# A change to a kernel

A Trainium2 kernel in Tile for eight cores. Each change is traced through the code before it is run; then its result is given, and at the end why.

## The inputs

From the reference program:

~~~python
D_MODEL = 1024
BATCH = 1
SEQ = 512
DEPTH = 1
CONV_DIM = 1024
CONV_WIDTH = 3
DIFF_HEADS = 8
DIFF_HEAD_DIM = 64
DIFF_V_DIM = 2 * DIFF_HEAD_DIM
Q_BLOCK = 128
N_BUCKETS = 32
MAX_DISTANCE = 128
MEM_LEN = 256
CROSS_HEADS = 4
CROSS_HEAD_DIM = D_MODEL // CROSS_HEADS
PEER_HEADS = 8
N_KEYS = 128
N_EXPERTS = N_KEYS * N_KEYS
PEER_TOPK = 16
PEER_DK = 256
PEER_DK_HALF = PEER_DK // 2
PEER_CHUNK = 128
IN_SPLITS = [CONV_DIM, CONV_DIM, CONV_DIM,
             DIFF_HEADS * 2 * DIFF_HEAD_DIM,
             DIFF_HEADS * 2 * DIFF_HEAD_DIM,
             DIFF_HEADS * DIFF_V_DIM,
             D_MODEL, D_MODEL]
IN_COLS = sum(IN_SPLITS)
kernel_name = "hybrid_conv_diffattn_peer_block"
~~~

The reference program's inputs, by name, type and shape, before any split over the cores:

~~~text
x: bfloat16 [1, 512, 1024]
mem: bfloat16 [1, 256, 1024]
norm_mix_g: bfloat16 [1, 1024]
w_in: bfloat16 [1, 1024, 8192]
conv_w: bfloat16 [1, 3, 1024]
w_conv_out: bfloat16 [1, 1024, 1024]
lambda_q1: bfloat16 [1, 64]
lambda_k1: bfloat16 [1, 64]
lambda_q2: bfloat16 [1, 64]
lambda_k2: bfloat16 [1, 64]
subln_g: bfloat16 [1, 128]
w_attn_out: bfloat16 [1, 1024, 1024]
w_mix_out: bfloat16 [1, 1024, 1024]
rel_bias: bfloat16 [32, 8]
norm_cross_g: bfloat16 [1, 1024]
norm_mem_g: bfloat16 [1, 1024]
w_cq: bfloat16 [1, 1024, 1024]
w_ckv: bfloat16 [1, 1024, 2048]
w_co: bfloat16 [1, 1024, 1024]
norm_ffn_g: bfloat16 [1, 1024]
w_pq: bfloat16 [1, 1024, 2048]
sub_keys: bfloat16 [1, 2, 8, 128, 128]
peer_u: bfloat16 [1, 16384, 1024]
peer_v: bfloat16 [1, 16384, 1024]
final_g: bfloat16 [1024]
~~~

## The kernel

This version passes the check below. Parts that the changes do not touch are left out, as marked.

~~~python
import math
import numpy as np
import concourse.bass as bass
from concourse import mybir
BF = mybir.dt.bfloat16
F16 = mybir.dt.float16
F32 = mybir.dt.float32
U16 = mybir.dt.uint16
I32 = mybir.dt.int32
AF = mybir.ActivationFunctionType
ALU = mybir.AluOpType
AX = mybir.AxisListType
ALL = ("core_a", "core_b", "hbm")
GROUPS = [list(range(8))]
def input_shard_spec():
    return {
        "peer_u": (None, ALL, None),
        "peer_v": (None, ALL, None),
        "rel_bias": (None, ALL),
    }
def _bucket_table():
    d = np.arange(-127, 256)
# ... lines 23 to 28 left out
    for m in range(383):
        if d[m] >= 0:
            oh[b[m], m] += 1.0
            oh[31, m] -= 1.0
        else:
            oh[32, m] = -1e30
    return oh
def kernel(tc, ins, outs):
# ... lines 37 to 41 left out
    def act(o, i, f, **k):
        return nc.scalar.activation(o, i, f, **k)
    def tt(o, a, b, op, e=None):
        return (e or nc.vector).tensor_tensor(o, a, b, op)
    def stt(o, a, s, b, op0, op1, **k):
        return nc.vector.scalar_tensor_tensor(o, a, s, b, op0, op1, **k)
    def ts(o, a, s1, s2, op0, op1=None, e=None, **k):
        if op1 is None:
            return (e or nc.vector).tensor_scalar(o, a, s1, None, op0, **k)
        return (e or nc.vector).tensor_scalar(o, a, s1, s2, op0, op1, **k)
    mm = nc.tensor.matmul
    ident_np = nc.inline_tensor(np.eye(128, dtype=np.float32), name="c_ident")
    oh_np = nc.inline_tensor(_bucket_table(), name="c_oh")
    iota_np = nc.inline_tensor(np.tile(np.repeat(np.arange(128, dtype=np.float16), 16), (128, 1)), name="c_iota")
    slots = []
    for a in range(16):
        nb = 16 if a == 0 else 8 if a == 1 else 5 if a < 4 else 3 if a < 8 else 1
        slots += [(a, b) for b in range(nb)]
    NS = len(slots)
    slotid_np = nc.inline_tensor(np.tile(np.arange(NS, dtype=np.float32), (128, 1)), name="c_slot")
    fscr = nc.dram_tensor("fscr", [1, 384], F32)
    with tc.sbuf_pool(name="P", bufs=1) as P, tc.sbuf_pool(name="W", bufs=8) as W, tc.psum_pool(
        name="ps", bufs=1
    ) as PS:
        def pmm(shape=(128, 512), dt=F32, n="mm"):
            return PS.tile(list(shape), dt, name="mm", tag="mm", bufs=5)
        def ptp(shape, dt):
            return PS.tile(list(shape), dt, name="tp", tag="tp", bufs=2)
        def psm(shape, dt=F32):
            return PS.tile(list(shape), dt, name="sm", tag="sm", bufs=1)
        def w16(shape, dt=BF, n="w16"):
            return W.tile(list(shape), dt, name=n, tag="w16")
        pa_cm = tc.sbuf_pool(name="A", bufs=1)
        A = pa_cm.__enter__()
        def t2(shape, dt, n):
            return A.tile(list(shape), dt, name=n, tag="t2", bufs=6)
        ms_cm = tc.manual_schedule()
        ms_cm.__enter__()
        def gated(ins, dep):
            if dep is not None:
                tc.add_manual_dep(
                    ins.ins,
                    dep.ins.name,
                    mybir.DependencyInfo(mybir.DependencyClass.Sync, mybir.DependencyReason.DATA),
                    reason="load order",
                )
        warm = A.tile([128, 256], BF, name="warm")
        nc.vector.memset(warm[:], 0.0)
        wps = pmm((128, 256))
        for _ in range(14):
            mm(wps[:], warm[:, 0:128], warm[:], start=True, stop=True)
        identf = P.tile([128, 128], F32, name="identf")
        nc.gpsimd.dma_start(out=identf[:], in_=ident_np[:, :])
        gv0 = A.tile([8, 128], BF, name="gv0")
        nc.gpsimd.dma_start(out=gv0[:], in_=ins["norm_mix_g"][0].rearrange("(k p) -> k p", p=128))
        rb = A.tile([33, 1], BF, name="rb")
        nc.vector.memset(rb[:], 1.0)
        nc.gpsimd.dma_start(out=rb[0:32, :], in_=ins["rel_bias"][:, :])
        ohm = A.tile([33, 383], F32, name="ohm")
        nc.gpsimd.dma_start(out=ohm[:], in_=oh_np[:, :])
        xn = [t2([128, 1024], BF, "xn") for _ in range(4)]
        for h in (slice(0, 512), slice(512, 1024)):
            for tb in range(4):
                e = nc.sync if tb < 2 else nc.scalar
                e.dma_start(out=xn[tb][:, h], in_=ins["x"][0, tb * 128 : tb * 128 + 128, h])
        nc.scalar.preload_act_table_set("natural_log_exp_and_others")
        vecs = A.tile([48, 128], BF, name="vecs")
        nc.vector.memset(vecs[:], 0.0)
        for r, n in ((1, "norm_cross_g"), (2, "norm_mem_g"), (3, "norm_ffn_g")):
            nc.gpsimd.dma_start(out=vecs[r * 8 : r * 8 + 8, :], in_=ins[n][0].rearrange("(k p) -> k p", p=128))
        nc.gpsimd.dma_start(out=vecs[32:40, :], in_=ins["final_g"].rearrange("(k p) -> k p", p=128))
        nc.gpsimd.dma_start(out=vecs[40:41, :], in_=ins["subln_g"][:, :])
        for r, n in enumerate(["lambda_q1", "lambda_k1", "lambda_q2", "lambda_k2"]):
            nc.gpsimd.dma_start(out=vecs[44 + r : 45 + r, 0:64], in_=ins[n][:, :])
        onesf = P.tile([128, 128], F32, name="onesf")
        nc.vector.memset(onesf[:], 1.0)
        onesh = P.tile([128, 128], F16, name="onesh")
        nc.vector.memset(onesh[:], 1.0)
        onesb = P.tile([128, 128], BF, name="onesb")
        nc.vector.memset(onesb[:], 1.0)
        epst = P.tile([128, 3], F32, name="epst")
# ... lines 123 to 125 left out
        identb = P.tile([128, 128], BF, name="identb")
        identh = P.tile([128, 128], F16, name="identh")
        nc.vector.tensor_copy(identb[:], identf[:])
        nc.vector.tensor_copy(identh[:], identf[:])
        rbf = A.tile([33, 1], F32, name="rbf")
        nc.vector.tensor_copy(rbf[:], rb[:])
        w_in = w16([128, 8, 8, 128], n="w_in")
        wiv = ins["w_in"][0].rearrange("(k p) (s c) -> p s k c", p=128, s=8)
        def load_in(*ss):
            for s in ss:
                nc.sync.dma_start(out=w_in[:, s], in_=wiv[:, s, :, bass.ds(col0, 128)])
        load_in(3, 4, 5, 1, 2)
        frow = A.tile([1, 383], F32, name="frow")
        hank = A.tile([128, 256], F32, name="hank")
        memw = w16([128, 8192], n="memw")
        xhl = w16([128, 2, 8, 512], F16, n="xhl")
        xhi, xlo = xhl[:, 0], xhl[:, 1]
        def bias_row():
            fps = psm([1, 383])
            mm(fps[:], rbf[:], ohm[:], start=True, stop=True)
            nc.vector.tensor_copy(frow[:], fps[:])
        def rstd_of(o, ss, n, eps):
            act(o, ss, AF.Ln, scale=1.0 / n, bias=epst[:, eps : eps + 1])
            act(o, o, AF.Exp, scale=-0.5)
        vt = P.tile([128, 48], F32, name="vt")
        gm1 = P.tile([128, 8], F32, name="gm1")
        tpv = ptp([128, 8], BF)
        nc.tensor.transpose(tpv[:], gv0[:], identb[0:8, 0:8])
        nc.vector.tensor_copy(gm1[:], tpv[:])
        def proj(s, p=None, lo=True, hi=True):
            p = p or pmm()
            for part, on in ((xhi, hi), (xlo, lo)):
                if on:
                    for k in range(8):
                        mm(
                            p[:],
                            w_in[:, s, k],
                            part[:, k],
                            start=(part is xhi and k == 0),
                            stop=(k == 7 and (part is xlo or not lo)),
                        )
            return p
        ssx = A.tile([128, 4], F32, name="ssx")
        rx = A.tile([128, 4], F32, name="rx")
        R = A.tile([128, 512], F32, name="R")
        R8 = A.tile([128, 512], F32, name="R8")
        R2 = A.tile([128, 512], F32, name="R2")
        def xsq(tb):
            jq = t2([128, 1024], BF, "jq")
            act(jq[:], xn[tb][:], AF.Square, accum_out=ssx[:, tb : tb + 1])
        pq_, pk_ = pmm(), pmm()
        tps_ = {}
        def x_t(k):
            tps_[k] = tp = (ptp, ptp, pmm, pmm)[k % 4]((128, 512), BF)
            for tb in range(4):
                nc.tensor.transpose(tp[:, tb * 128 : tb * 128 + 128], xn[tb][:, k * 128 : k * 128 + 128], identb[:])
        def x_hl(k):
            tp = tps_[k]
            act(xhi[:, k], tp[:], AF.Copy, scale=gm1[:, k : k + 1])
            stt(xlo[:, k], tp[:], gm1[:, k : k + 1], xhi[:, k], ALU.mult, ALU.subtract)
        def qk_hi(p, s_, k):
            mm(p[:], w_in[:, s_, k], xhi[:, k], start=(k == 0), stop=False)
        for k in range(4):
            x_t(k)
            x_hl(k)
        bias_row()
        for k in range(4, 8):
            x_t(k)
            x_hl(k)
            qk_hi(pq_, 3, 2 * k - 8)
            qk_hi(pq_, 3, 2 * k - 7)
        for k in range(8):
            qk_hi(pk_, 4, k)
        nc.sync.dma_start(out=fscr[:, 0:383], in_=frow[:])
        load_in(0)
        nc.sync.dma_start(out=hank[:], in_=bass.AP(fscr[:, :].tensor, 0, [[1, 128], [1, 256]]))
        load_in(6, 7)
        nc.sync.dma_start(out=vecs[41:44, :], in_=ins["conv_w"][0, :, bass.ds(col0, 128)])
        memh = memw[:].bitcast(F16)
        mn = memw[:, 0:2048].rearrange("p (k c) -> p k c", k=2)
        wkv = memw[:, 2048:4096].rearrange("p (s k c) -> p s k c", s=2, k=8)
        mT = memw[:, 4096:6144].rearrange("p (k m) -> p k m", k=8)
        wgf = memw[:, 4096:6144].bitcast(F32).rearrange("p (k c) -> p k c", k=8)
        wgk = memh[:, 6144:7168].rearrange("p (k c) -> p k c", k=8)
        wgv = memh[:, 7168:8192].rearrange("p (k c) -> p k c", k=8)
        wgl = memh[:, 2048:3072].rearrange("p (k c) -> p k c", k=8)
        nc.sync.dma_start(out=mn, in_=ins["mem"][0].rearrange("(k p) c -> p k c", p=128))
        wkvv = ins["w_ckv"][0].rearrange("(k p) (s c) -> p s k c", p=128, s=2)
        for s in range(2):
            nc.sync.dma_start(out=wkv[:, s], in_=wkvv[:, s, :, bass.ds(col0, 128)])
        xo = A.tile([64, 1024], BF, name="xo")
        nc.sync.dma_start(out=xo[:], in_=ins["x"][0, bass.ds(tok0, 64), :])
        keysn = P.tile([128, 2, 128], BF, name="keysn")
        def neww():
            return w16([128, 8, 1024])
        def loadw(t, name, ks=range(0, 8, 2), dep=None, c0=0):
            v = ins[name][0].rearrange("(k p) c -> p k c", p=128)
            for k in ks:
                gated(nc.sync.dma_start(out=t[:, k : k + 2], in_=v[:, k : k + 2, c0 : c0 + 1024]), dep)
        wconv, wattn, wmix, wcq = (neww() for _ in range(4))
        loadw(wconv, "w_conv_out")
        loadw(wattn, "w_attn_out")
        loadw(wmix, "w_mix_out")
        uview = ins["peer_u"][0].rearrange("(i p) d -> p i d", p=128)
        uns = []
        def uload(n, dep=None):
            for _ in range(n):
                un = P.tile([128, 1024], BF, name="un", bufs=4)
                gated(nc.sync.dma_start(out=un[:], in_=uview[:, len(uns), :]), dep)
                uns.append(un[:])
        kr = w16([128, 8192], F16)
        kva = kr[:, 0:6144].rearrange("p (r f) -> p r f", r=8)
        for tb in range(4):
            xsq(tb)
        rstd_of(rx[:], ssx[:], 1024, 0)
        proj(3, pq_, hi=False)
        proj(4, pk_, hi=False)
        rps = psm([128, 512])
        for tb in range(4):
            dgh = A.tile([128, 128], F16, name="dgh", bufs=4)
            dgl = A.tile([128, 128], F16, name="dgl", bufs=4)
            ts(dgh[:], identf[:], rx[:, tb : tb + 1], None, ALU.mult)
            stt(dgl[:], identf[:], rx[:, tb : tb + 1], dgh[:], ALU.mult, ALU.subtract)
            for part, first in ((dgh, True), (dgl, False)):
                mm(rps[:, tb * 128 : tb * 128 + 128], onesh[:], part[:], start=first, stop=not first)
        vv = A.tile([128, 4, 128], F16, name="vv")
        pv_ = pmm((128, 4, 128))
        for tb in range(4):
            for k in range(8):
                mm(pv_[:, tb], xhi[:, k, tb * 128 : tb * 128 + 128], w_in[:, 5, k], start=(k == 0), stop=(k == 7))
        act(R8[:], rps[:], AF.Copy, scale=0.125)
        act(R[:], rps[:], AF.Copy)
        act(R2[:], R[:], AF.Square)
        def hilo(p, r, n):
            f = t2([128, 512], F32, n)
            hi = A.tile([128, 512], F16, name=n + "h")
            lo = A.tile([128, 512], F16, name=n + "l")
            tt(f[:], p[:], r[:], ALU.mult)
            act(hi[:], f[:], AF.Copy)
            tt(lo[:], f[:], hi[:], ALU.subtract)
            return hi, lo
        qh, ql = hilo(pq_, R8, "q")
        kh, kl = hilo(pk_, R, "k")
        for tb in range(4):
            act(vv[:, tb], pv_[:, tb], AF.Copy, scale=rx[:, tb : tb + 1])
        tpv = ptp([128, 48], BF)
        nc.tensor.transpose(tpv[:], vecs[:], identb[0:48, 0:48])
        nc.vector.tensor_copy(vt[:], tpv[:])
        gmix, gcr, gmem, gffn, gfin = (vt[:, 8 * i : 8 * i + 8] for i in range(5))
        subg = P.tile([128, 1], F32, name="subg")
        ts(subg[:], vt[:, 40:41], 0.8, None, ALU.mult)
        lp = P.tile([128, 2], F32, name="lp")
        tt(lp[:, 0:1], vt[:, 44:45], vt[:, 45:46], ALU.mult)
        tt(lp[:, 1:2], vt[:, 46:47], vt[:, 47:48], ALU.mult)
        le = P.tile([128, 2], F32, name="le")
        nlam = P.tile([128, 1], F32, name="nlam")
        def lam():
            lps = psm([128, 2])
            mm(lps[:], onesf[:], lp[:], start=True, stop=True)
            act(le[:], lps[:], AF.Exp)
            tt(nlam[:], le[:, 1:2], le[:, 0:1], ALU.subtract)
            ts(nlam[:], nlam[:], -0.2, None, ALU.add)
        DD = A.tile([128, 256], F32, name="DD")
        nc.vector.tensor_copy(DD[:], hank[:, ::-1])
        snz = P.tile([128, 8, 2, 64], F16, name="snz")
        sng = P.tile([128, 8, 2, 64], F32, name="sng")
        oT = P.tile([128, 512], F16, name="oT")
        rz_ = P.tile([128, 8, 2, 64], F16, name="rz_")
        ro = P.tile([128, 8, 64], F16, name="ro")
        rg = P.tile([128, 8, 2, 64], F32, name="rg")
        def send(cc_, sem, dst, src, pat, kind="rearrange"):
            inc = cc_.remote_dma_broadcast_einops(dst, src, remote_sem=sem, **{kind: pat})
            cc_.wait_inc(sem, inc, acquire=[dst])
        marks = P.tile([1, 8], F32, name="marks")
        nmark = [0]
        def mark():
            nmark[0] += 1
            return nc.gpsimd.memset(marks[:, nmark[0] - 1 : nmark[0]], 0.0)
        ab = {}
        def att_s(i):
            w = (i + 1) * 128
            S = [pmm((128, 512)) for _ in range(2)]
            qs = slice(i * 128, i * 128 + 128)
            nm = A.tile([128, 2], F32, name="nm", bufs=2)
            d = min(w, 256)
            for n, (a, b) in enumerate(((qh, kh), (qh, kl), (ql, kh))):
                for c in range(2):
                    cs = slice(c * 64, c * 64 + 64)
                    mm(S[c][:, 0:w], a[cs, qs], b[cs, 0:w], start=(n == 0), stop=(n == 2))
            ab[i] = S, nm, w, d
        def att_e(i):
            S, nm, w, d = ab[i]
            for c in range(2):
                tt(S[c][:, w - d : w], S[c][:, w - d : w], DD[:, 256 - d :], ALU.add)
            for c in range(2):
                nc.vector.tensor_reduce(nm[:, c : c + 1], S[c][:, 0:w], AX.X, ALU.max, negate=True)
            pe = A.tile([128, 2, 512], F16, name="pe", bufs=2)
            z = A.tile([128, 2], F32, name="z", bufs=2)
            for c in range(2):
                act(pe[:, c, 0:w], S[c][:, 0:w], AF.Exp, bias=nm[:, c : c + 1], accum_out=z[:, c : c + 1])
            ab[i] = pe, z, w
        def att_a(i):
            pe, z, w = ab[i]
            rz = A.tile([128, 3], F32, name="rz", bufs=2)
            nc.vector.reciprocal(rz[:, 0:2], z[:])
            stt(rz[:, 2:3], z[:, 0:1], rz[:, 1:2], nlam[:], ALU.mult, ALU.mult)
            at = A.tile([128, 512], F16, name="at", bufs=2)
            stt(at[:, 0:w], pe[:, 1, 0:w], rz[:, 2:3], pe[:, 0, 0:w], ALU.mult, ALU.add)
            ab[i] = (at, rz)
        def att_p(i):
            at, rz = ab[i]
            tp = ptp([128, 4, 128], F16)
            for j in range(i + 1):
                nc.tensor.transpose(tp[:, j], at[:, j * 128 : j * 128 + 128], identh[:])
            aT = A.tile([128, 4, 128], F16, name="aT", bufs=2)
            act(aT[:, 0 : i + 1], tp[:, 0 : i + 1], AF.Copy)
            ab[i] = (aT, rz)
        def att_v(i):
            aT, rz = ab[i]
            po = psm([128, 128])
            for j in range(i + 1):
                mm(po[:], aT[:, j], vv[:, j], start=(j == 0), stop=(j == i))
            sso = A.tile([128, 1], F32, name="sso", bufs=2)
            jk = A.tile([128, 128], F32, name="jk", bufs=2)
            act(jk[:], po[:], AF.Square, scale=rz[:, 0:1], accum_out=sso[:])
            rstd_of(sso[:], sso[:], 128, 1)
            ab[i] = po, sso, rz
        def att_n(i):
            po, sso, rz = ab[i]
            on = A.tile([128, 128], F16, name="on", bufs=2)
            ts(on[:], po[:], sso[:], rz[:, 0:1], ALU.mult, ALU.mult)
            ab[i] = on
        def att_t(i):
            tp = ptp([128, 128], F16)
            nc.tensor.transpose(tp[:], ab[i][:], identh[:])
            return act(oT[:, i * 128 : i * 128 + 128], tp[:], AF.Copy, scale=subg[:])
        def bl(t):
            return t[:, 0:512].rearrange("p (s t) -> p s t", s=8)
        ssm = A.tile([128, 2], F32, name="ssm")
        rm = A.tile([128, 2], F32, name="rm")
        kvs = P.tile([128, 3, 256], F16, name="kvs")
        Rm = A.tile([128, 256], F32, name="Rm")
        def mem_sq(tb):
            act(t2([128, 1024], BF, "jq")[:], mn[:, tb], AF.Square, accum_out=ssm[:, tb : tb + 1])
        dgm = []
        def mem_rstd():
            rstd_of(rm[:], ssm[:], 1024, 0)
        def mem_dg():
            for tb in range(2):
                dg = A.tile([128, 128], F32, name="dg", bufs=2)
                ts(dg[:], identf[:], rm[:, tb : tb + 1], None, ALU.mult)
                dgm.append(dg)
        def mem_stats():
            rps = psm([128, 256])
            for tb in range(2):
                mm(rps[:, tb * 128 : tb * 128 + 128], onesf[:], dgm[tb][:], start=True, stop=True)
            act(Rm[:], rps[:], AF.Copy)
        def mem_w():
            gb = gmem.unsqueeze(2).to_broadcast([128, 8, 128])
            tt(wgf, wkv[:, 0], gb, ALU.mult, nc.gpsimd)
            nc.gpsimd.tensor_copy(wgk, wgf)
            tt(wgl, wgf, wgk, ALU.subtract, nc.gpsimd)
            tt(wgv, wkv[:, 1], gb, ALU.mult, nc.gpsimd)
        def mem_t(k, e=None):
            tp = ptp([128, 2, 256], BF)
            for j in range(2):
                for tb in range(2):
                    nc.tensor.transpose(
                        tp[:, j, tb * 128 : tb * 128 + 128], mn[:, tb, (k + j) * 128 : (k + j) * 128 + 128], identb[:]
                    )
            if e == "act":
                act(mT[:, k : k + 2], tp[:], AF.Copy)
            else:
                nc.vector.tensor_copy(mT[:, k : k + 2], tp[:])
        def mem_k():
            p = pmm((128, 256))
            for k in range(8):
                mm(p[:], wgk[:, k], mT[:, k], start=(k == 0), stop=False)
                mm(p[:], wgl[:, k], mT[:, k], start=False, stop=(k == 7))
            kf = A.tile([128, 256], F32, name="kf")
            tt(kf[:], p[:], Rm[:], ALU.mult)
            act(kvs[:, 0], kf[:], AF.Copy)
            tt(kvs[:, 1], kf[:], kvs[:, 0], ALU.subtract)
        def mem_v():
            p = pmm((128, 2, 128))
            for mt in range(2):
                ms = slice(mt * 128, mt * 128 + 128)
                for k in range(8):
                    mm(p[:, mt], mT[:, k, ms], wgv[:, k], start=(k == 0), stop=(k == 7))
            for mt in range(2):
                act(kvs[:, 2, mt * 128 : mt * 128 + 128], p[:, mt], AF.Copy, scale=rm[:, mt : mt + 1])
        def half(p, s_, part, ks=range(8), last=False):
            for k in ks:
                mm(p[:], w_in[:, s_, k], part[:, k], start=(part is xhi and k == 0), stop=(last and k == 7))
        gts = [t2([128, 512], F32, "gt") for _ in range(2)]
        def gate(g, p):
            tt(gts[g][:], p[:], R[:], ALU.mult)
            ts(gts[g][:], gts[g][:], -80.0, None, ALU.max)
        def gate2(g):
            act(gts[g][:], gts[g][:], AF.Exp, scale=-1.0)
        def gate3(g):
            act(gts[g][:], gts[g][:], AF.Ln, bias=onesf[:, 0:1])
            act(sng[:, :, g, :], bl(gts[g]), AF.Exp, scale=-1.0)
        p = pmm()
        half(p, 1, xhi)
        half(p, 1, xlo, range(0, 4))
        att_s(0)
        lam()
        mem_w()
        half(p, 1, xlo, range(4, 8), True)
        att_e(0)
        mem_sq(0)
        att_a(0)
        cc = t2([128, 512], F32, "cc")
        tt(cc[:], p[:], R2[:], ALU.mult)
        p = pmm()
        half(p, 2, xhi)
        att_s(1)
        att_e(1)
        half(p, 2, xlo, last=True)
        att_p(0)
        mem_sq(1)
        u = A.tile([128, 514], F32, name="u")
        nc.gpsimd.memset(u[:, 0:2], 0.0)
        tt(u[:, 2:514], p[:], cc[:], ALU.mult)
        cv = t2([128, 512], F32, "cv")
        act(cv[:], u[:, 2:514], AF.Copy, scale=vt[:, 43:44])
        att_s(2)
        att_v(0)
        att_a(1)
        att_e(2)
        p = pmm()
        half(p, 0, xhi)
        att_p(1)
        stt(cv[:], u[:, 1:513], vt[:, 42:43], cv[:], ALU.mult, ALU.add)
        stt(cv[:], u[:, 0:512], vt[:, 41:42], cv[:], ALU.mult, ALU.add)
        att_n(0)
        att_s(3)
        half(p, 0, xlo, last=True)
        att_v(1)
        att_a(2)
        att_e(3)
        att_t(0)
        mem_rstd()
        tt(cv[:], cv[:], R[:], ALU.mult)
        zz = t2([128, 512], F32, "zz")
        tt(zz[:], p[:], cv[:], ALU.mult)
        att_p(2)
        act(snz[:, :, 0, :], bl(zz), AF.Copy)
        att_n(1)
        att_a(3)
        mem_dg()
        g1 = tt(snz[:, :, 1, :], bl(zz), snz[:, :, 0, :], ALU.subtract)
        cx = tc.collective(replica_groups=GROUPS, shared_outs=[rz_[:], ro[:], rg[:], kva], sems=4)
        cc_ = cx.__enter__()
        sz, so, sg_, sk = cc_.sems
        send(cc_, sz, rz_[:].rearrange("p r i t -> p r (i t)"), snz[:].rearrange("p r i t -> p r (i t)"), "R p S f -> S p R f")
        loadw(wcq, "w_cq", (0, 2), mark())
        p6, p7 = pmm(), pmm()
        half(p6, 6, xhi, last=True)
        half(p7, 7, xhi, range(0, 4))
        att_v(2)
        att_t(1)
        half(p7, 7, xhi, range(4, 6))
        att_p(3)
        att_n(2)
        mem_t(0)
        att_v(3)
        gate(0, p6)
        half(p7, 7, xhi, range(6, 8), last=True)
        att_t(2)
        att_n(3)
        mem_t(2)
        gate2(0)
        att_t(3)
        send(cc_, so, ro[:], oT[:].rearrange("p (s t) -> p s t", s=8), "R p S f -> S p R f")
        loadw(wcq, "w_cq", (4, 6), mark())
        gate(1, p7)
        mem_t(4)
        mem_t(6)
        gate2(1)
        H0, H1 = range(0, 4), range(4, 8)
        def seg(ps, w, part, ks, first, last, cts=range(8)):
            pair = isinstance(ps, list)
            for ct in cts:
                o = ps[ct // 4][:, ct % 4] if pair else ps[:, ct]
                for j, k in enumerate(ks):
                    mm(
                        o,
                        w[:, k, ct * 128 : ct * 128 + 128],
                        part[:, k],
                        start=(first and j == 0 and ct % (4 if pair else 8) == 0),
                        stop=(last and j == len(ks) - 1 and ct % (4 if pair else 8) == (3 if pair else 7)),
                    )
        def ppair():
            return [pmm((128, 4, 64)) for _ in range(2)]
        py = pmm((128, 8, 64))
        seg(py, wconv, rz_[:, :, 0], H0, True, False)
        gate3(0)
        gate3(1)
        send(cc_, sg_, rg[:].rearrange("p r i t -> p r (i t)"), sng[:].rearrange("p r i t -> p r (i t)"), "R p S f -> S p R f")
        uload(4, mark())
        mem_stats()
        seg(py, wconv, rz_[:, :, 0], H1, False, False)
        seg(py, wconv, rz_[:, :, 1], H0, False, False)
        mem_k()
        mem_v()
        send(cc_, sk, kva, kvs[:].rearrange("p i m -> p (i m)"), "R p f -> S p R f", "repeat")
        g1 = mark()
        cx.__exit__(None, None, None)
        tp = ptp([128, 8, 64], BF)
        for k in range(8):
            nc.tensor.transpose(tp[:, k], xo[:, k * 128 : k * 128 + 128], identb[0:64, 0:64])
        xoT = P.tile([128, 8, 64], BF, name="xoT")
        act(xoT[:], tp[:], AF.Copy)
        seg(py, wconv, rz_[:, :, 1], H1, False, True)
        pa_cm.__exit__(None, None, None)
        C_cm = tc.sbuf_pool(name="C", bufs=1, reuse_waits="tile")
        C = C_cm.__enter__()
        def c2(n, dt=F32, shape=(128, 8, 64)):
            return C.tile(list(shape), dt, name=n, tag="c2", bufs=4)
        def c1(n, dt=F16, shape=(128, 8, 64)):
            return C.tile(list(shape), dt, name=n, tag="c1", bufs=7)
        wco, una = neww(), neww()
        wpq = C.tile([128, 8, 256], BF, name="wpq")
# ... lines 551 to 562 left out
        hfa = C.tile([128, 8, 8, 64], F16, name="hfa")
        hx = tc.collective(replica_groups=GROUPS, shared_outs=[hfa[:]], sems=1)
        hc_ = hx.__enter__()
        UT = [w16([128, 8, 8, 128]), w16([128, 8, 8, 128])]
        udone = [0]
        def utr(n, e=None, alloc=None, more=False, later=None):
            for _ in range(n):
                i = udone[0]
                if i == 16:
                    return
                udone[0] += 1
                tp = (alloc or (pmm if more and i % 5 > 1 else ptp))((128, 8, 128), BF)
                for k in range(8):
                    nc.tensor.transpose(tp[:, k], uns[i][:, k * 128 : k * 128 + 128], identb[:])
                if later is not None:
                    later.append((UT[i // 8][:, i % 8], tp))
                elif e == "act" or (e is None and i % 2):
                    act(UT[i // 8][:, i % 8], tp[:], AF.Copy)
                else:
                    nc.vector.tensor_copy(UT[i // 8][:, i % 8], tp[:])
        def lin2(ps, w, hi, lo, first=True, mid=None):
            if lo is not None:
                seg(ps, w, hi, H0, first, False)
                seg(ps, w, hi, H1, False, False)
                if mid:
                    mid()
                hi, first = lo, False
            seg(ps, w, hi, range(8), first, True, H0)
            seg(ps, w, hi, range(8), first, True, H1)
        def b8(v, n=8):
            return v.unsqueeze(1).to_broadcast([128, n, 64])
        def b64(v):
            return v.unsqueeze(2).to_broadcast([128, v.shape[1], 64])
        def halves():
            return (slice(0, 4), slice(4, 8))
        def split(f, n, outh=None):
            hi = c1(n + "h")
            lo = c1(n + "l")
            return hi, lo
        def sqsum(px):
            sq = c1("sq", BF)
            for h in halves():
                act(sq[:, h], px[h.start // 4][:], AF.Square)
            def mid():
                ss = psm([128, 64])
                for k in range(8):
                    mm(ss[:], onesb[:], sq[:, k], start=(k == 0), stop=(k == 7))
                mid.ss = ss
            return mid
# ... lines 612 to 622 left out
        for h in halves():
            tt(m1[:, h], m1[:, h], m2[:, h], ALU.add)
            tt(mgl[:, h], m1[:, h], mgh[:, h], ALU.subtract)
        px1 = ppair()
        for h in halves():
            mm(px1[h.start // 4][:], identb[:], xoT[:, h], start=True, stop=False)
        lin2(px1, wmix, mgh, mgl, first=False)
        hcf = c2("hcf")
        hch = c1("hch")
# ... lines 632 to 634 left out
        for h in halves():
            tt(hcf[:, h], px1[h.start // 4][:], b64(gcr[:, h]), ALU.mult)
            tt(hcl[:, h], hcf[:, h], hch[:, h], ALU.subtract)
        mid = sqsum(px1)
        utr(1, "act")
        x1h = c1("x1h")
        x1l = c1("x1l")
        for h in halves():
            act(x1h[:, h], px1[h.start // 4][:], AF.Copy)
        for h in halves():
            tt(x1l[:, h], px1[h.start // 4][:], x1h[:, h], ALU.subtract)
        rc = C.tile([128, 64], F32, name="rc")
        def mid_c():
            mid()
            act(rc[:], mid.ss[:], AF.Ln, scale=1.0 / 1024, bias=epst[:, 0:1])
            act(rc[:], rc[:], AF.Exp, scale=-0.5, bias=epst[:, 2:3])
        pcq = ppair()
        lin2(pcq, wcq, hch, hcl, mid=mid_c)
# ... lines 653 to 657 left out
        for h in halves():
            tt(cqf[:, h], pcq[h.start // 4][:], b8(rc[:], 4), ALU.mult)
            tt(cql[:, h], cqf[:, h], cqh[:, h], ALU.subtract)
        utr(1, "act")
        Sx = [pmm((128, 256)), pmm((128, 256))]
        ex = c2("ex", F32, (128, 2, 256))
        pxn = c1("pxn", F16, (128, 2, 256))
# ... lines 665 to 679 left out
        nmx = C.tile([128, 2], F32, name="nmx")
        zx = C.tile([128, 2], F32, name="zx")
        for hl in range(2):
            nc.vector.tensor_reduce(nmx[:, hl : hl + 1], Sx[hl][:], AX.X, ALU.max, negate=True)
            act(ex[:, hl], Sx[hl][:], AF.Exp, bias=nmx[:, hl : hl + 1], accum_out=zx[:, hl : hl + 1])
        for hl in range(2):
            nc.vector.reciprocal(zx[:, hl : hl + 1], zx[:, hl : hl + 1])
            ts(pxn[:, hl], ex[:, hl], zx[:, hl : hl + 1], None, ALU.mult)
        coT = c1("coT")
        pT = c1("pT", F16, (128, 2, 2, 128))
        def xpt(hl):
            tp = ptp([128, 2, 128], F16)
            for mt in range(2):
                nc.tensor.transpose(tp[:, mt], pxn[:, hl, mt * 128 : mt * 128 + 128], identh[:])
            act(pT[:, hl], tp[:], AF.Copy)
        pcos = []
        def xpv(hl):
            if not pcos:
                pcos.append(pmm((128, 8, 64)))
            pco = pcos[0]
            for hp in range(2):
                for dt in range(2):
                    kt = 4 * hl + 2 * hp + dt
                    for mt in range(2):
                        mm(
# ... lines 705 to 711 left out
        keysT = C.tile([128, 2, 128], BF, name="keysT")
        for h in halves():
            mm(px2[h.start // 4][:], identh[:], x1h[:, h], start=True, stop=False)
            mm(px2[h.start // 4][:], identh[:], x1l[:, h], start=False, stop=False)
        late = []
        utr(1, alloc=psm, later=late)
        utr(1, alloc=pmm, later=late)
        xpt(0)
        xpt(1)
        act(late[0][0], late[0][1][:], AF.Copy)
        nc.vector.tensor_copy(late[1][0], late[1][1][:])
        xpv(0)
        utr(1, "act")
        xpv(1)
        uload(4)
        seg(px2, wco, coT, H0, False, False)
        seg(px2, wco, coT, H1, False, True)
        xg = c2("xg")
        mid = sqsum(px2)
        for h in halves():
            tt(xg[:, h], px2[h.start // 4][:], b64(gffn[:, h]), ALU.mult)
        tp = ptp([128, 2, 128], BF)
        for c in range(2):
            nc.tensor.transpose(tp[:, c], keysn[:, c], identb[:])
        nc.vector.tensor_copy(keysT[:], tp[:])
        x2s = P.tile([128, 8, 64], F32, name="x2s")
        hfh = c1("hfh")
        rf = C.tile([128, 64], F32, name="rf")
# ... lines 740 to 749 left out
        for h in halves():
            act(x2s[:, h], px2[h.start // 4][:], AF.Copy)
        utr(16, more=True)
        actt = w16([128, 16, 512])
        qf = C.tile([128, 4, 2, 128], F16, name="qf")
        sc = C.tile([128, 8, 128], F32, name="sc")
        def query(q):
            p = pmm((128, 2, 128))
            for c in range(2):
                for k in range(8):
                    mm(
                        p[:, c],
                        wpq[:, k, c * 128 : c * 128 + 128],
                        hfa[:, :, k, q * 16 : q * 16 + 16],
                        start=(k == 0),
                        stop=(k == 7),
                    )
            return act(qf[:, q], p[:], AF.Copy)
        def scores(q):
            p = psm((128, 2, 128))
            for c in range(2):
                mm(p[:, c], qf[:, q, c], keysT[:, c], start=True, stop=True)
            act(sc[:, 2 * q : 2 * q + 2], p[:], AF.Copy)
        v16 = C.tile([128, 8, 16], F32, name="v16")
        i16 = C.tile([128, 8, 16], U16, name="i16")
        def top_keys(g0):
            gs = (g0, g0 + 1)
            s2 = [C.tile([128, 128], F32, name="s2", bufs=4) for _ in gs]
            for g in gs:
                nc.vector.max(v16[:, g, 0:8], sc[:, g])
            for n, g in enumerate(gs):
                nc.vector.match_replace(s2[n][:], v16[:, g, 0:8], sc[:, g], -3.0e38)
            for n, g in enumerate(gs):
                nc.vector.max(v16[:, g, 8:16], s2[n][:])
            for n, g in enumerate(gs):
                nc.vector.max_index(i16[:, g, 0:8], v16[:, g, 0:8], sc[:, g])
                nc.vector.max_index(i16[:, g, 8:16], v16[:, g, 8:16], s2[n][:])
        last_act = [None]
        def umm(lo, hi):
            for i in range(lo, hi):
                p = pmm((128, 4, 8, 16))
                for k in range(8):
                    mm(
                        p[:],
                        UT[i // 8][:, i % 8, k],
                        hfa[:, :, k, :].rearrange("p r (q t) -> p q r t", q=4),
                        start=(k == 0),
                        stop=(k == 7),
                    )
                last_act[0] = act(actt[:, i], p[:].rearrange("p q r t -> p (q r t)"), AF.Gelu)
        v4 = v16[:].rearrange("p (h c) k -> p h c k", c=2)
        i4 = C.tile([128, 4, 2, 16], F32, name="i4")
        cand = C.tile([128, 4, NS], F32, name="cand")
        ce = C.tile([128, 4, NS], F32, name="ce")
        tsv = C.tile([128, 4, 16], F32, name="tsv")
        tci = C.tile([128, 4, 16], U16, name="tci")
        sg = C.tile([128, 4, 16], F32, name="sg")
        ebase = C.tile([128, 16], F32, name="ebase")
        nc.vector.memset(ebase[:], math.e)
        tcf = C.tile([128, 4, 16], F32, name="tcf")
        sel = C.tile([128, 4, 16], F32, name="sel")
        zs = C.tile([128, 4], F32, name="zs")
        selh = C.tile([128, 4, 16, 3], F16, name="selh")
        seli = C.tile([128, 4, 3, 16], I32, name="seli")
        selr = C.tile([64, 8, 48], F16, name="selr")
        selT = C.tile([128, 3, 64], F16, name="selT")
        def top_pairs(pr, mid=None):
            qs = slice(pr * 2, pr * 2 + 2)
            nc.vector.tensor_copy(i4[:, qs], i16[:].rearrange("p (h c) k -> p h c k", c=2)[:, qs])
            ts(i4[:, qs, 0], i4[:, qs, 0], 128.0, None, ALU.mult)
            off = 0
            for a0, na, nb in ((0, 1, 16), (1, 1, 8), (2, 2, 5), (4, 4, 3), (8, 8, 1)):
                def sl(t):
                    return t[:, qs, off : off + na * nb].rearrange("p h (a b) -> p h a b", b=nb)
                def av(t):
                    return t[:, qs, 0, a0 : a0 + na].unsqueeze(3).to_broadcast([128, 2, na, nb])
                def bv(t):
                    return t[:, qs, 1, 0:nb].unsqueeze(2).to_broadcast([128, 2, na, nb])
# ... lines 828 to 831 left out
            s3 = {h: C.tile([128, NS], F32, name="s3", bufs=2) for h in hs}
# ... lines 833 to 838 left out
            for h in hs:
                nc.vector.max_index(tci[:, h, 0:8], tsv[:, h, 0:8], cand[:, h])
                nc.vector.max_index(tci[:, h, 8:16], tsv[:, h, 8:16], s3[h][:])
            tt(sg[:, qs], tsv[:, qs], tsv[:, qs, 0:1].to_broadcast([128, 2, 16]), ALU.subtract)
            tt(sg[:, qs], ebase[:].unsqueeze(1).to_broadcast([128, 2, 16]), sg[:, qs], ALU.pow, nc.gpsimd)
            nc.vector.tensor_copy(tcf[:, qs], tci[:, qs])
            for h in hs:
                if mid and h == hs[1]:
                    mid()
                for k in range(16):
                    jk2 = C.tile([128, NS], F32, name="jk2", bufs=6)
# ... lines 850 to 868 left out
        def sel_send(pr):
            send(
                gc_,
                gc_.sems[4 + pr],
                selr[pr * 32 : pr * 32 + 32],
                selh[:, 2 * pr : 2 * pr + 2].rearrange("p q k j -> p q (k j)"),
                "R (S t) q f -> S (q t) R f",
            )
        def sel_t(pr):
            ps_ = slice(pr * 32, pr * 32 + 32)
            tps = ptp([128, 3, 32], F16)
            sv = selr[:].rearrange("p r (k j) -> p (r k) j", j=3)
            for j in range(3):
                nc.tensor.transpose(tps[:, j], sv[ps_, :, j], identh[ps_, ps_])
            act(selT[:, :, ps_], tps[:], AF.Copy)
# ... lines 884 to 887 left out
        def onehots(q):
            o = ohb[:, q % 2]
            qs = slice(q * 16, q * 16 + 16)
            for j in range(2):
                tt(o[:, j], iota[:], selT[:, j, qs].unsqueeze(1).to_broadcast([128, 128, 16]), ALU.is_equal)
            tt(o[:, 0], o[:, 0], selT[:, 2, qs].unsqueeze(1).to_broadcast([128, 128, 16]), ALU.mult)
        def gmm(q):
            o = ohb[:, q % 2]
            for t0, n, al in ((0, 4, ptp), (4, 4, ptp), (8, 4, pmm), (12, 4, pmm)):
                pg = al((128, n, 128), F32)
                for r in range(n):
                    t = t0 + r
                    mm(pg[:, r], o[:, 1, :, t], o[:, 0, :, t], start=True, stop=True)
                act(
                    Gown[:, q].rearrange("p c i t -> p (c i) t")[:, :, t0 : t0 + n],
                    pg[:].rearrange("p q e -> p e q"),
                    AF.Copy,
                )
        def wmul(q, i0=0, i1=16):
            a3 = actt[:, i0:i1, q * 128 : q * 128 + 128].rearrange("p i (r t) -> p i r t", r=8)
            tt(a3, a3, Grecv[:, q, :, i0:i1].rearrange("p r i t -> p i r t"), ALU.mult)
        def vmm(q, half, mid=None):
            for d0 in range(half * 4, half * 4 + 4, 2):
                p = pmm((128, 2, 128))
# ... lines 912 to 925 left out
        def gsend(q, cc_=None, sem=None):
            send(
                cc_ or gc_,
                sem or gc_.sems[q],
                Grecv[:, q].rearrange("p r i t -> p r (i t)"),
                Gown[:, q].rearrange("p c i t -> p c (i t)"),
                "R p S f -> S p R f",
            )
        gq = query(0)
        slot = C.tile([128, NS], F32, name="slot")
        nc.sync.dma_start(out=slot[:], in_=slotid_np[:, :])
        iota = C.tile([128, 128, 16], F16, name="iota")
# ... lines 938 to 940 left out
        for half in range(2):
# ... lines 942 to 984 left out
        def ysend(q):
            send(yc, yc.sems[q], yw[:, 1, q], yw[:, 0, q], "R p S f -> S p R f")
# ... lines 987 to 990 left out
        def fin_a(q):
            qs = slice(q * 16, q * 16 + 16)
            py = psm([128, 8, 16])
            mm(py[:], identf[:], x2s[:, :, qs], start=True, stop=False)
            for r in range(8):
                mm(py[:], identb[:], yw[:, 1, q, r], start=False, stop=(r == 7))
            sq = C.tile([128, 8, 16], BF, name="sqf", bufs=2)
            act(sq[:], py[:], AF.Square)
            xf = C.tile([128, 8, 16], F16, name="xf", bufs=2)
            tt(xf[:], py[:], gfin.unsqueeze(2).to_broadcast([128, 8, 16]), ALU.mult)
            fs[q] = sq, xf
        xall = c2("xall", F32, (128, 8, 48))
        def fin_r(q):
            qs = slice(q * 16, q * 16 + 16)
            yr = c2("yr", F32, (128, 128))
            nc.vector.tensor_reduce(yr[:], yw[:, 1, q].rearrange("p r f -> p f r"), AX.X, ALU.add)
            tt(xall[:, :, qs], yr[:].rearrange("p (k t) -> p k t", k=8), x2s[:, :, qs], ALU.add)
        def fin_x(q, n):
            qs = slice(q * 16, q * 16 + n)
            sq = c1("sq0", BF, (128, 8, n))
            act(sq[:], xall[:, :, qs], AF.Square)
            xf = c1("xf0", F16, (128, 8, n))
            tt(xf[:], xall[:, :, qs], gfin.unsqueeze(2).to_broadcast([128, 8, n]), ALU.mult)
            fs[q] = sq, xf
        def fin_b(q, n=16):
# ... lines 1016 to 1020 left out
            r = C.tile([n, 1], F32, name="rfin%d" % q)
# ... lines 1022 to 1029 left out
        def fin_o(dst, q, n, dep=None):
            gated(nc.sync.dma_start(out=dst, in_=fa[q * 32 : q * 32 + n]), dep)
# ... lines 1032 to 1058 left out
~~~

## The check

Each version is built for the chip and then run in the instruction-level simulator with its race detector on. The run must end, and the outputs must be finite and agree with the reference within bounds. A version can fail by a data race, a semaphore race, a deadlock, NaN or inf, wrong values, a read of memory that it has not written, or a refusal by the build. The simulator fills memory that was never written with NaN and refuses most reads of bytes that still belong to an earlier tile. Tile gives a tile its slot at its first write; tiles of one tag take their slots in the order in which the code first writes them, while other ready work may be reordered; a deadlock over slots is found when the kernel is built.

## Change 1, to the kernel above

~~~diff
--- before.py
+++ after.py
@@ -3,6 +3,7 @@
 import concourse.bass as bass
 from concourse import mybir
 BF = mybir.dt.bfloat16
+F32R = mybir.dt.float32r
 F16 = mybir.dt.float16
 F32 = mybir.dt.float32
 U16 = mybir.dt.uint16
@@ -138,8 +139,14 @@
         frow = A.tile([1, 383], F32, name="frow")
         hank = A.tile([128, 256], F32, name="hank")
         memw = w16([128, 8192], n="memw")
-        xhl = w16([128, 2, 8, 512], F16, n="xhl")
-        xhi, xlo = xhl[:, 0], xhl[:, 1]
+        xr = w16([128, 8, 512], F32R, n="xr")
+        w32 = w16([128, 4, 8, 128], F32R, n="w32")
+        wslot = {3: 0, 4: 1, 5: 2, 1: 3, 2: 0, 0: 1, 6: 2, 7: 3}
+        def wcast(s_, e):
+            if e is nc.scalar:
+                act(w32[:, wslot[s_]], w_in[:, s_], AF.Copy)
+            else:
+                e.tensor_copy(w32[:, wslot[s_]], w_in[:, s_])
         def bias_row():
             fps = psm([1, 383])
             mm(fps[:], rbf[:], ohm[:], start=True, stop=True)
@@ -152,19 +159,6 @@
         tpv = ptp([128, 8], BF)
         nc.tensor.transpose(tpv[:], gv0[:], identb[0:8, 0:8])
         nc.vector.tensor_copy(gm1[:], tpv[:])
-        def proj(s, p=None, lo=True, hi=True):
-            p = p or pmm()
-            for part, on in ((xhi, hi), (xlo, lo)):
-                if on:
-                    for k in range(8):
-                        mm(
-                            p[:],
-                            w_in[:, s, k],
-                            part[:, k],
-                            start=(part is xhi and k == 0),
-                            stop=(k == 7 and (part is xlo or not lo)),
-                        )
-            return p
         ssx = A.tile([128, 4], F32, name="ssx")
         rx = A.tile([128, 4], F32, name="rx")
         R = A.tile([128, 512], F32, name="R")
@@ -181,25 +175,32 @@
                 nc.tensor.transpose(tp[:, tb * 128 : tb * 128 + 128], xn[tb][:, k * 128 : k * 128 + 128], identb[:])
         def x_hl(k):
             tp = tps_[k]
-            act(xhi[:, k], tp[:], AF.Copy, scale=gm1[:, k : k + 1])
-            stt(xlo[:, k], tp[:], gm1[:, k : k + 1], xhi[:, k], ALU.mult, ALU.subtract)
-        def qk_hi(p, s_, k):
-            mm(p[:], w_in[:, s_, k], xhi[:, k], start=(k == 0), stop=False)
+            if k % 2:
+                ts(xr[:, k], tp[:], gm1[:, k : k + 1], None, ALU.mult)
+            else:
+                act(xr[:, k], tp[:], AF.Copy, scale=gm1[:, k : k + 1])
+        def half(p, s_, ks=range(8)):
+            for k in ks:
+                mm(p[:], w32[:, wslot[s_], k], xr[:, k], start=(k == 0), stop=(k == 7))
         for k in range(4):
             x_t(k)
             x_hl(k)
         bias_row()
+        wcast(3, nc.vector)
+        wcast(5, nc.gpsimd)
         for k in range(4, 8):
             x_t(k)
             x_hl(k)
-            qk_hi(pq_, 3, 2 * k - 8)
-            qk_hi(pq_, 3, 2 * k - 7)
-        for k in range(8):
-            qk_hi(pk_, 4, k)
+            half(pq_, 3, range(2 * k - 8, 2 * k - 6))
+        wcast(4, nc.vector)
+        half(pk_, 4)
+        wcast(1, nc.gpsimd)
+        wcast(2, nc.gpsimd)
         nc.sync.dma_start(out=fscr[:, 0:383], in_=frow[:])
         load_in(0)
         nc.sync.dma_start(out=hank[:], in_=bass.AP(fscr[:, :].tensor, 0, [[1, 128], [1, 256]]))
         load_in(6, 7)
+        wcast(0, nc.gpsimd)
         nc.sync.dma_start(out=vecs[41:44, :], in_=ins["conv_w"][0, :, bass.ds(col0, 128)])
         memh = memw[:].bitcast(F16)
         mn = memw[:, 0:2048].rearrange("p (k c) -> p k c", k=2)
@@ -233,13 +234,13 @@
                 un = P.tile([128, 1024], BF, name="un", bufs=4)
                 gated(nc.sync.dma_start(out=un[:], in_=uview[:, len(uns), :]), dep)
                 uns.append(un[:])
-        kr = w16([128, 8192], F16)
+        kr = w16([128, 8192], F16, n="kr")
         kva = kr[:, 0:6144].rearrange("p (r f) -> p r f", r=8)
         for tb in range(4):
             xsq(tb)
         rstd_of(rx[:], ssx[:], 1024, 0)
-        proj(3, pq_, hi=False)
-        proj(4, pk_, hi=False)
+        pv_ = pmm()
+        half(pv_, 5)
         rps = psm([128, 512])
         for tb in range(4):
             dgh = A.tile([128, 128], F16, name="dgh", bufs=4)
@@ -249,10 +250,6 @@
             for part, first in ((dgh, True), (dgl, False)):
                 mm(rps[:, tb * 128 : tb * 128 + 128], onesh[:], part[:], start=first, stop=not first)
         vv = A.tile([128, 4, 128], F16, name="vv")
-        pv_ = pmm((128, 4, 128))
-        for tb in range(4):
-            for k in range(8):
-                mm(pv_[:, tb], xhi[:, k, tb * 128 : tb * 128 + 128], w_in[:, 5, k], start=(k == 0), stop=(k == 7))
         act(R8[:], rps[:], AF.Copy, scale=0.125)
         act(R[:], rps[:], AF.Copy)
         act(R2[:], R[:], AF.Square)
@@ -266,8 +263,13 @@
             return hi, lo
         qh, ql = hilo(pq_, R8, "q")
         kh, kl = hilo(pk_, R, "k")
-        for tb in range(4):
-            act(vv[:, tb], pv_[:, tb], AF.Copy, scale=rx[:, tb : tb + 1])
+        vT = t2([128, 512], F16, "vT")
+        tt(vT[:], pv_[:], R[:], ALU.mult)
+        def v_t():
+            tp = ptp([128, 4, 128], F16)
+            for tb in range(4):
+                nc.tensor.transpose(tp[:, tb], vT[:, tb * 128 : tb * 128 + 128], identh[:])
+            act(vv[:], tp[:], AF.Copy)
         tpv = ptp([128, 48], BF)
         nc.tensor.transpose(tpv[:], vecs[:], identb[0:48, 0:48])
         nc.vector.tensor_copy(vt[:], tpv[:])
@@ -414,9 +416,6 @@
                     mm(p[:, mt], mT[:, k, ms], wgv[:, k], start=(k == 0), stop=(k == 7))
             for mt in range(2):
                 act(kvs[:, 2, mt * 128 : mt * 128 + 128], p[:, mt], AF.Copy, scale=rm[:, mt : mt + 1])
-        def half(p, s_, part, ks=range(8), last=False):
-            for k in ks:
-                mm(p[:], w_in[:, s_, k], part[:, k], start=(part is xhi and k == 0), stop=(last and k == 7))
         gts = [t2([128, 512], F32, "gt") for _ in range(2)]
         def gate(g, p):
             tt(gts[g][:], p[:], R[:], ALU.mult)
@@ -427,72 +426,71 @@
             act(gts[g][:], gts[g][:], AF.Ln, bias=onesf[:, 0:1])
             act(sng[:, :, g, :], bl(gts[g]), AF.Exp, scale=-1.0)
         p = pmm()
-        half(p, 1, xhi)
-        half(p, 1, xlo, range(0, 4))
+        half(p, 1)
         att_s(0)
         lam()
+        wcast(6, nc.scalar)
         mem_w()
-        half(p, 1, xlo, range(4, 8), True)
         att_e(0)
-        mem_sq(0)
+        v_t()
         att_a(0)
         cc = t2([128, 512], F32, "cc")
         tt(cc[:], p[:], R2[:], ALU.mult)
         p = pmm()
-        half(p, 2, xhi)
+        half(p, 2)
         att_s(1)
         att_e(1)
-        half(p, 2, xlo, last=True)
         att_p(0)
-        mem_sq(1)
         u = A.tile([128, 514], F32, name="u")
         nc.gpsimd.memset(u[:, 0:2], 0.0)
         tt(u[:, 2:514], p[:], cc[:], ALU.mult)
         cv = t2([128, 512], F32, "cv")
         act(cv[:], u[:, 2:514], AF.Copy, scale=vt[:, 43:44])
+        p = pmm()
+        half(p, 0)
         att_s(2)
         att_v(0)
         att_a(1)
         att_e(2)
-        p = pmm()
-        half(p, 0, xhi)
         att_p(1)
         stt(cv[:], u[:, 1:513], vt[:, 42:43], cv[:], ALU.mult, ALU.add)
         stt(cv[:], u[:, 0:512], vt[:, 41:42], cv[:], ALU.mult, ALU.add)
-        att_n(0)
-        att_s(3)
-        half(p, 0, xlo, last=True)
-        att_v(1)
-        att_a(2)
-        att_e(3)
-        att_t(0)
-        mem_rstd()
         tt(cv[:], cv[:], R[:], ALU.mult)
         zz = t2([128, 512], F32, "zz")
         tt(zz[:], p[:], cv[:], ALU.mult)
-        att_p(2)
         act(snz[:, :, 0, :], bl(zz), AF.Copy)
-        att_n(1)
-        att_a(3)
-        mem_dg()
+        wcast(7, nc.scalar)
+        att_n(0)
+        att_s(3)
         g1 = tt(snz[:, :, 1, :], bl(zz), snz[:, :, 0, :], ALU.subtract)
         cx = tc.collective(replica_groups=GROUPS, shared_outs=[rz_[:], ro[:], rg[:], kva], sems=4)
         cc_ = cx.__enter__()
         sz, so, sg_, sk = cc_.sems
         send(cc_, sz, rz_[:].rearrange("p r i t -> p r (i t)"), snz[:].rearrange("p r i t -> p r (i t)"), "R p S f -> S p R f")
         loadw(wcq, "w_cq", (0, 2), mark())
+        att_v(1)
+        att_a(2)
+        att_e(3)
+        att_t(0)
+        att_p(2)
+        mem_sq(0)
+        mem_sq(1)
+        mem_rstd()
+        att_n(1)
+        att_a(3)
+        mem_dg()
         p6, p7 = pmm(), pmm()
-        half(p6, 6, xhi, last=True)
-        half(p7, 7, xhi, range(0, 4))
+        half(p6, 6)
+        half(p7, 7, range(0, 4))
         att_v(2)
         att_t(1)
-        half(p7, 7, xhi, range(4, 6))
+        half(p7, 7, range(4, 6))
         att_p(3)
         att_n(2)
         mem_t(0)
         att_v(3)
         gate(0, p6)
-        half(p7, 7, xhi, range(6, 8), last=True)
+        half(p7, 7, range(6, 8))
         att_t(2)
         att_n(3)
         mem_t(2)
~~~

### Trace

1. Hunks in order.
 - Adds `F32R`.
 - Replaces `xhl` by `xr` and `w32` (tag "w16", pool W, bufs=8) and adds `wslot` and `wcast`.
 - Removes `proj`.
 - `x_hl` writes `xr`. `half` moves up and reads `w32` and `xr`. Casts of 3, 5, 4, 1, 2 and 0 are added.
 - `kr` gets a name.
 - `pv_` becomes a [128, 512] projection. `vT` (tag "t2") and `v_t` (tag "tp") are new.
 - The late `half` is removed.
 - The attention, conv and memory sequence is reordered: `half(p, 0)` before `att_s(2)`, the collective before `att_v(1)`, and casts of 6 and 7 on ScalarE.

2. Sizes. `xr` is 8·512·4 = 16384 bytes per partition. `w32` is 4·8·128·4 = 16384 bytes. `w_in` is 8·8·128·2 = 16384 bytes. The slot of the tag does not grow, so pool W does not grow.

3. Are there enough "w16" slots? Tiles now live early: `w_in`, `xr`, `w32`, `memw`, `wconv`, `wattn`, `wmix`, `wcq`, `kr`. That is nine for eight slots, one more than before. First writes run `w_in`, `xr` (`x_hl(0)`), `w32` (`wcast(3, ...)`), `memw` (load of `mn`), `wconv`, `wattn`, `wmix`: seven. The eighth and ninth are `wcq` and `kr`, in whichever order the collective places them.
 The ninth needs a tile to end. The last reader of `w_in` is `wcast(7, nc.scalar)`, since `half` now reads `w32` only. That line stands before `cx = tc.collective(...)`, so before both `loadw(wcq, ...)` and the send into `kva`. It waits only for `load_in(6, 7)`, which is earlier on the sync queue, and for the matmuls of section 1. No cycle closes through the slot.

4. Can a peer write `kva` while this core still reads `w_in`? If `kr` takes that slot, the peer needs this core's readiness. `kva` is in `shared_outs`, and the collective is entered after the last `w_in` reader in code. The Trainium skill does not say how readiness is signalled. Tile is what derives release dependencies for the slot, and `hfa` is likewise a shared output, in a pool that reuses memory. No printed line lets the send go ahead of the release; a small doubt remains.

5. Later "w16" tiles. `wco` and `una` formerly took over the slots of `w_in` and `xhl`, both ending at the last half of section 7. Now `xr` and `w32` end there and serve them. `UT` and `actt` follow `memw`, `wconv` and the rest as before. The balance is the same.

6. `w32` slots by hand. The casts go 3→0, 5→2, 4→1, 1→3, 2→0, 0→1, 6→2, 7→3.
 - Cast 2 overwrites slot 0 after `half(pq_, 3, ...)` has been emitted through k=7.
 - Cast 0 overwrites slot 1 after `half(pk_, 4)`.
 - Cast 6 overwrites slot 2 after `half(pv_, 5)`.
 - Cast 7 overwrites slot 3 after the only `half(p, 1)`.
 Readers then find 1 in slot 3, 2 in 0, 0 in 1, 6 in 2 and 7 in 3. Each overwrite follows the old reader in code, so Tile records the WAR.

7. Are the source weights there? `load_in(3, 4, 5, 1, 2)` precedes all five early casts. `load_in(0)` and `load_in(6, 7)` precede `wcast(0, nc.gpsimd)`. Sections 6 and 7 are cast later still.

8. Is `xr` written before its use? At k=4, `half(pq_, 3, range(0, 2))` reads chunks 0 and 1. At k=5 it reads 2 and 3. At k=7 it reads 6 and 7, and `x_hl(7)` comes just before. Start falls at k=0 and stop at k=7. The transposes in between go to other tiles, hence other banks, so `first_mm` clears nothing of `pq_`.

9. Operand legality. GpSimd casts read and write SBUF only. VectorE `ts` has one PSUM input and writes SBUF. Both matmul operands are `F32R`, each produced by an instruction writing that dtype, and the 512-column fp32 output fills one bank. `ldweights` does not take fp32r, but plain `matmul` loads it itself.

10. V path. `half(pv_, 5)` gives V transposed: 128 features by 512 tokens. `tt(vT[:], pv_[:], R[:], ALU.mult)` scales each token column by `R`, written earlier. `v_t` transposes four 128-blocks into `vv[:, tb]`, token by feature as before. `v_t()` precedes `att_v(0)`. The fp16 transposes have unit step and even runs, so every element lands at its own address.

11. PSUM "mm", five slots, counted as if in rotation: pq A, pk B, pv C, p1 D, S0 E and A, p2 B, S1 C and D, p0 E, S2 A and B, S3 C and D, p6 E, p7 A. S1's second tile needs the slot of one of S0's two tiles or of p1 (`att_e(0)` and `cc`, both earlier). S2's second needs the slot of p2 or of one of S1's two tiles (`u` and `att_e(1)`, both earlier). Every release precedes its taker in code.

12. "sm", one slot: `po` of 0 ends at `att_n(0)`, before `att_v(1)`; `att_n(1)` is before `att_v(2)`; `att_n(2)` before `att_v(3)`; `att_n(3)` before `mem_stats`. This closes.

13. Rotations of two. `att_a(2)` takes `rz` of 0 after `att_n(0)`. `att_a(3)` comes after `att_n(1)`. `att_e(3)` takes `pe` of 1 after `att_a(1)`. `att_p(2)` takes `aT` of 0 after `att_v(0)`. `att_n(2)` takes `on` of 0 after `att_t(0)`, and `att_n(3)` follows `att_t(1)`. All hold.

14. "t2", six slots: after `xn` and `jq` come q, k, `vT`, `cc`, `cv`, `zz`, two `jq`, two `gt`. The first `jq` needs q's tile, finished in `hilo`. The `gt` pair needs `vT` (read by `v_t`) and `cc` (read by `u`). No wait points forward.

15. Python names: `p` for `u` is still section 2's when read, since `p = pmm()` follows `cv`. `half` is rebound by `for half in range(2)` only after its last printed call. `mem_rstd` follows both `mem_sq` calls and precedes `mem_dg`.

16. x·g is a product of two bf16 numbers, at most 16 significant bits; bf16 weights are exact. Does an fp32r matmul keep those bits? The Trainium skill does not say. If it rounds to about fp16's width, q and k lose what the `xlo` pass gave. Sections 6 and 7 already ran on `xhi` alone, but expert selection downstream could amplify an error in the others. This stays open as the main numeric risk.

17. Weighing: no certain fault appears. The riskiest new access is the ninth "w16" tile in `w_in`'s slot, closed by `wcast(7, nc.scalar)` standing before the collective. Remaining doubts are fp32r precision and readiness on a reused slot. The forecast is a pass.

Verdict before the run: it passes the check (chance of passing: 76 in 100).

### Result

The version passed the check.

## Why change 1 passed

A near version read memory that it had not written, or went out of bounds:

~~~text
concourse.bass_interp.WorkerFailure: Worker process crashed during simulation: 1 (exit code 1), 2 (exit code 1), 3 (exit code 1), 4 (exit code 1), 5 (exit code 1), 6 (exit code 1), 7 (exit code 1), 8 (exit code 1)
Worker 1 raised RuntimeError: Attempt to read data for sbuf tensor w_in_176 (id: 23) accessed memory that's uninitialized
(The other workers' errors are in this exception's `raised`, and on stderr.)
~~~

From that version to this one:

~~~diff
--- before.py
+++ after.py
@@ -197,9 +197,9 @@
         wcast(1, nc.gpsimd)
         wcast(2, nc.gpsimd)
-        wcast(0, nc.gpsimd)
         nc.sync.dma_start(out=fscr[:, 0:383], in_=frow[:])
         load_in(0)
         nc.sync.dma_start(out=hank[:], in_=bass.AP(fscr[:, :].tensor, 0, [[1, 128], [1, 256]]))
         load_in(6, 7)
+        wcast(0, nc.gpsimd)
         nc.sync.dma_start(out=vecs[41:44, :], in_=ins["conv_w"][0, :, bass.ds(col0, 128)])
         memh = memw[:].bitcast(F16)
~~~

The easiest break is a cast traced before its load. `load_in(3, 4, 5, 1, 2)` fills five of the eight sections of `w_in`; section 0 comes from the later `load_in(0)`. In this version `wcast(0, nc.gpsimd)` stands after `load_in(0)` and `load_in(6, 7)`, so Tile has a recorded write of `w_in[:, 0]` on which to make the GpSimd read depend.

The near version put the cast before `load_in(0)`. Tile derives read-after-write from the accesses already traced. Moving the cast up therefore does not make it wait for the load; the load becomes a later write that must follow the cast. The read met unwritten bytes, and all eight workers crashed. Worker 1 names `w_in_176` as "uninitialized". The message gives no section; section 0 follows from the diff, because the moved `wcast(0, nc.gpsimd)` is the only difference and it reads `w_in[:, 0]`.

That tracing order decides comes from Tile's dependency tracking; the order itself is in the code. Casts 6 and 7 are safe the same way, standing well after `load_in(6, 7)`.

The ninth "w16" tile is served because `wcast(7, nc.scalar)`, the last reader of `w_in`, precedes `cx = tc.collective(`. What the near version's read would return on a chip is not run.

The trace in hindsight. The forecast was right. Step 7 decided it: `load_in(0)` precedes `wcast(0, nc.gpsimd)`, exactly what the near version lacked. The last step ranked the slot takeover higher.

Step 3 is false in "It waits only for `load_in(6, 7)`" and the section 1 matmuls. ScalarE's queue is strict FIFO, so cast 7 also waits behind `act(snz[:, :, 0, :], bl(zz), AF.Copy)`, which needs `half(p, 0)`. None of that needs `wcq` or `kr`, so the conclusion stands.

Step 4 rested on a guess about readiness, and step 5 partly on the left-out loads of `wco` and `una`. The pass settles the doubts about fp32r precision and slot reuse for this simulated run alone; the chip is not run.

To carry over. When a change adds an on-chip copy of weights loaded in several pieces, check for each piece that its load is traced before its cast, because Tile does not make a read wait for a write that the code issues later.
